# A change to a kernel

A Trainium2 kernel in raw Bass. Each change is traced through the code before it is run; then its result is given, and at the end why.

## The inputs

From the reference program:

~~~python
D_MODEL = 1024
BATCH = 1
SEQ = 512
DEPTH = 1
D_MIX = D_MODEL
D_GROUP = D_MIX // 4
HEAD_DIM = 64
N_HEADS = D_GROUP // HEAD_DIM
Q_BLOCK = 128
RWKV_LORA = 32
CONV_WIDTH = 4
LRU_C = 8.0
RMS_EPS = 1e-6
GN_EPS = 64e-5
N_RWKV_SHIFT = 3 * D_GROUP + 2 * RWKV_LORA
N_IN = 14 * D_GROUP + N_HEADS + 2 * RWKV_LORA
DEPTH_2 = 2
GRID_W = 64
CTX_LEN = 256
N_MIXERS = 4
GROUP_W = D_MODEL // N_MIXERS
MIX_W = N_MIXERS * GROUP_W
N_FOURIER = GROUP_W // HEAD_DIM
N_DIFF = GROUP_W // HEAD_DIM
DIFF_QK = HEAD_DIM // 2
DIFF_V = HEAD_DIM
N_NA = GROUP_W // HEAD_DIM
NA_KH_MAX = 8
NA_KW = 16
N_GMLP = GROUP_W // HEAD_DIM
CHUNK = 128
D_FF = 2816
CONV_W = 3
ROPE_BASE = 10000.0
EPS = 1e-6
IN_W = GROUP_W + 3 * GROUP_W + 3 * GROUP_W + 2 * GROUP_W
_drawn_inputs = setup_inputs
def setup_inputs(seed=0):
    out = dict(first_inputs(seed))
    for name, value in second_inputs(seed + 1).items():
        if name != "x":
            out[name + "_2"] = value
    return out
def setup_inputs(seed=0):
    import zlib
    import numpy as np
    out = dict(_drawn_inputs(seed))
    spreads = {}
    factors = {'rwkv_w2': 8.0,
     'rwkv_a0': 4.527,
     'rwkv_a2': 4.866,
     'rwkv_k_k': 4.205,
     'rwkv_k_a': 3.335,
     'rwkv_ln_g': 4.309,
     'rwkv_ln_b': 8.0,
     'lru_b_a': 8.0,
     'lru_b_x': 8.0,
     'g_mix_2': 8.0,
     'g_ffn_2': 6.663,
     'diff_qn_2': 8.0,
     'diff_kn_2': 8.0,
     'diff_lam_2': 8.0,
     'diff_subln_2': 64.0,
     'na_qn_2': 8.0,
     'na_kn_2': 8.0,
     'na_rpb_2': 64.0,
     'gmlp_norm_2': 8.0,
     'gmlp_b_2': 8.0,
     'ffn_conv_b_2': 7.089}
    for name, (base, spread) in spreads.items():
        noise = np.random.default_rng([zlib.crc32(name.encode()), seed]).standard_normal(out[name].shape)
        drawn = base * np.exp(spread * noise) if base else spread * noise
        out[name] = jnp.asarray(drawn.astype(out[name].dtype))
    for name, factor in factors.items():
        out[name] = (out[name] * factor).astype(out[name].dtype)
    return out
~~~

## The kernel

This version passes the check below. Parts that the changes do not touch are left out, as marked.

~~~python
from contextlib import ExitStack
import numpy as np
import concourse.bass as bass
from concourse import mybir
F32 = mybir.dt.float32
F32R = mybir.dt.float32r
ALU = mybir.AluOpType
ACT = mybir.ActivationFunctionType
AX = mybir.AxisListType.X
ds = bass.ds
P = 128
D = 1024
KD = D // P
S = 512
C = 256
NT = S // P
CT = C // P
MT = NT + CT
G = 256
H = 4
HD = 64
# ... lines 22 to 27 left out
PAD = 4
# ... lines 29 to 35 left out
ORDER = (LX, LX + 1, MISC, RK, RK + 1, RR, RR + 1, RV, RV + 1, GATE + 6, GATE + 7, FQ, FQ + 1,
# ... lines 37 to 67 left out
DK, DQ, NK, NQ, FO = 0, 2, 4, 6, 8
# ... lines 69 to 109 left out
        self.sem = ctx.enter_context(nc.semaphore(name))
        self.n = 0
        self.base = 0
    def up(self, instruction, by=1):
        instruction.then_inc(self.sem, by)
        self.n += by
        return self.n
def start_phase(K):
    for s in K.signals.values():
        s.base = s.n
# ... lines 120 to 141 left out
    K.met.n = goal
    start_phase(K)
def arena(K, ctx, name, shape, dtype=F32):
    K.serial += 1
    return ctx.enter_context(K.nc.sbuf_tensor(f"{name}_{K.serial}", shape, dtype))
# ... lines 147 to 153 left out
def const(K, name, rows=slice(0, P)):
# ... lines 155 to 159 left out
def prm(K, name, col=0, n=1, rows=slice(0, P)):
    a = PRM[name][0] + col
    return K.prm[rows, a:a + n]
def row(K, name, first=0, n=G):
# ... lines 164 to 194 left out
        rstd_ready.up(act.activation(rstd, rstd, ACT.Exp, scale=-0.5))
# ... lines 196 to 224 left out
def finish_norm(K, src, dst, parts, t, rstd, extra=None):
# ... lines 226 to 231 left out
        for n, (c0, w, _, _, total, ready, _) in enumerate(parts):
# ... lines 233 to 237 left out
        for _ in range(4):
            pe.matmul(K.ps[5][:, :], const(K, "ones"), table, start=True, stop=True)
    @K.block.scalar
    def _(act):
        exp_and_log(act)
        for n, (c0, w, _, _, _, _, eps) in enumerate(parts):
            act.wait_ge(stat.sem, stat.base + n + 1)
            link(act, K.act_step, act.activation(rstd[:, c0:c0 + w], banks[n][:, 0:w], ACT.Ln, bias=eps[:, 0:1],
                                                 scale=1.0 / D))
            rstd_ready.up(act.activation(rstd[:, c0:c0 + w], rstd[:, c0:c0 + w], ACT.Exp, scale=-0.5))
        if extra is not None:
            act.wait_ge(stat.sem, stat.base + len(parts) + 1)
            link(act, K.act_step, act.activation(extra[2], K.ps[7][:, :], ACT.Ln, bias=K.eps[:, 0:1], scale=1.0 / D))
            K.signals["extra_rstd"].up(act.activation(extra[2], extra[2], ACT.Exp, scale=-0.5))
        for n, (c0, w, _, shift, _, _, _) in enumerate(parts):
# ... lines 253 to 259 left out
        for n, (c0, w, gain, shift, _, _, _) in enumerate(parts):
# ... lines 261 to 272 left out
def split_moving(K, src, dst, w, units=range(KD)):
# ... lines 274 to 284 left out
def split_high(K, act, i, j, guard=True):
# ... lines 286 to 289 left out
    act.copy(K.w_high[:, q % 2], K.ring[:, q % RING]).then_inc(K.high_split.sem, 1)
def split_low(K, dve, i, j):
    q = K.unit + j
    dve.wait_ge(K.high_split.sem, i * RING + (K.high_split.n + j))
    dve.tensor_tensor(K.w_low[:, q % 2], K.ring[:, q % RING], K.w_high[:, q % 2].bitcast(F32),
                      ALU.subtract).then_inc(K.unit_used.sem, 1)
# ... lines 296 to 298 left out
        split_high(K, act, 0, 0, guard=False)
# ... lines 300 to 312 left out
def in_turns(eng, count, body, last_apart=False):
# ... lines 314 to 328 left out
def unit_part(K, pe, q, j, moving, s, pace=None, order=range(KD)):
    bank, a, b = ((j, 0, S), (4 + j, S, S + C))[s]
# ... lines 331 to 333 left out
        mm = three_products(pe, K.ps[bank][:, 0:b - a], weights(K, q, k), tuple(m[:, k, a:b] for m in moving),
                            n == 0, n == KD - 1)
    return mm
def project(K, count, with_ctx, evac_main, evac_ctx, moving, waits=None, paired=False, gather=None, beside=None,
# ... lines 338 to 340 left out
    first = K.unit
# ... lines 342 to 427 left out
def softmax_attention(K, items, neg_lam=None, beside=None, dve_beside=None, act_beside=None,
# ... lines 429 to 435 left out
    with ExitStack() as ctx:
# ... lines 437 to 451 left out
        def _(pe):
# ... lines 453 to 463 left out
            def paired_scores(t):
                if t >= 3:
                    pe.wait_ge(exped.sem, exped.base + t - 2)
                parts = [items[t + e]["scores"][0] for e in range(2)]
# ... lines 468 to 508 left out
        def _(dve):
            def maxima(t):
                kw, bias = items[t]["kw"], items[t]["bias"]
# ... lines 512 to 543 left out
        def _(act):
            def exponentials(t):
# ... lines 546 to 548 left out
                for c in range(n_comp):
                    act.wait_ge(max_ready.sem, max_ready.base + t * n_comp + c + 1)
                    exped.up(act.activation(probs[:, t % depth, c, 0:kw], score_tile(t, c, 0, kw), ACT.Exp,
                                            bias=neg_max[:, t, c:c + 1], accum_out=row_sum[:, t, c:c + 1]))
# ... lines 553 to 605 left out
def finish_recurrence(K, p, recurrent, small):
    y, spare, v_tok, bonus = recurrent
    stats, stats2 = small(672, NT * H), small(688, NT * H)
# ... lines 609 to 687 left out
def stick_breaking_attention(K, ctx, p, v, out, parts):
# ... lines 689 to 702 left out
    def _(pe):
# ... lines 704 to 711 left out
        def sums(n):
# ... lines 713 to 716 left out
            bank = K.ps[2 + n % 2]
# ... lines 718 to 748 left out
    def _(act):
        def soft(n):
# ... lines 751 to 758 left out
            link(act, K.act_step, act.activation(e[:, n % 2, t * P:S], e[:, n % 2, t * P:S], ACT.Exp,
                                                 scale=-1.0))
            zed.up(act.activation(e[:, n % 2, t * P:S], e[:, n % 2, t * P:S], ACT.Ln, bias=K.one[:, 0:1]))
        def weigh(n):
            h, t = steps[n]
            act.wait_ge(diff.sem, diff.base + n + 1)
            part = w[:, h % 2, t, t * P:S]
# ... lines 766 to 779 left out
        split_high(K, act, 0, 0, guard=False)
# ... lines 781 to 784 left out
    def _(dve):
        def soft(n):
# ... lines 787 to 790 left out
            part = sp[h % 2][t][:, t * P:S]
            link(dve, K.dve_step, dve.scalar_tensor_tensor(part, z[:, n % 2, t * P:S], 0.0,
                                                           e[:, n % 2, t * P:S], ALU.max, ALU.add))
            part = sp[h % 2][t][:, t * P:t * P + P]
# ... lines 795 to 833 left out
def recur_and_project(K, pairs, p, v, h, scratch, small):
# ... lines 835 to 867 left out
    M_BANK, T_BANK, W_BANK = (6, 2), (0, 3), (2, 0)
# ... lines 869 to 890 left out
    def first_high(act, n):
# ... lines 892 to 894 left out
        act.copy(K.w_high[:, n % 2], K.ring[:, q % RING]).then_inc(K.high_split.sem, 1)
    def first_low(dve, n):
# ... lines 897 to 899 left out
        dve.tensor_tensor(K.w_low[:, n % 2], K.ring[:, q % RING], K.w_high[:, n % 2].bitcast(F32),
                          ALU.subtract).then_inc(K.unit_used.sem, 1)
# ... lines 902 to 910 left out
    def _(pe):
        filler = [N_STEADY, 0]
        K.pairs_modulated, K.mods_summed, K.mods_copied = 0, sig["mods_summed"], sig["mods_copied"]
# ... lines 914 to 1017 left out
        def level_m(g, lev, b):
# ... lines 1019 to 1024 left out
            for hd, (e, i) in enumerate(heads):
                to = K.ps[M_BANK[b]][:, hd * HD:hd * HD + HD]
# ... lines 1027 to 1055 left out
        def advance(c):
# ... lines 1057 to 1072 left out
            for e, i in heads:
                to = K.ps[6][row64(e), i * HD:i * HD + HD]
                pe.matmul(to, b_tok[:, c, hcol(e, i)], u[:, hcol(e, i)], start=True, stop=False)
                pe.matmul(to, k_tok[:, c, hcol(e, i)], v_tok[:, c, hcol(e, i)], start=False, stop=True)
            for e, i in heads:
                to = K.ps[2 + e][:, P * 2 + i * HD:P * 2 + i * HD + HD]
# ... lines 1079 to 1120 left out
    def _(dve):
# ... lines 1122 to 1218 left out
        def take_products(c):
# ... lines 1220 to 1225 left out
            both = lambda ap: ap.rearrange("p e i t -> p (e i) t")
# ... lines 1227 to 1315 left out
    def _(act):
# ... lines 1317 to 1393 left out
        def finish(j):
            act.wait_ge(K.unit_done.sem, done(j))
            to, bank = p[:, ORDER[j], PAD:PAD + S], bank_of(j)[:, :]
# ... lines 1397 to 1438 left out
    K.unit = K.unit_used.n = FIRST_ENTRIES
    K.high_split.n = N1T + len(ORDER)
# ... lines 1441 to 1444 left out
    for _ in range(min(n, MOD_PAIRS - K.pairs_modulated)):
# ... lines 1446 to 1473 left out
        mm = pe.matmul(K.ps[6][:, j * MOD_ROWS:(j + 1) * MOD_ROWS], K.mods_by_row[:, which, j * P:j * P + P],
                       const(K, "fold"), start=True, stop=True)
    return mm
def take_modulations(K, dve, which):
    first, groups = ((0, MOD_PASS[0]), (MOD_PASS[0], MOD_PASS[1]))[which]
    bias = prm(K, "b_ada", 0, 2 * 6 * KD)
# ... lines 1480 to 1491 left out
    for layer in range(2):
# ... lines 1493 to 1498 left out
def modulated_norm(K, layer, which, with_ctx, h, t, rstd, sums, gain=None, eps=None, extra=None):
    shift = 3 * KD * which
    parts = []
# ... lines 1502 to 1505 left out
    base = K.signals["low_ready"].n
# ... lines 1507 to 1516 left out
def norm_steps(K, layer, p, jobs, names, block, width, bank, sq, rs):
    squared, summed, inv, done = (K.signals[n] for n in ("square", "stat", "rstd", "normed"))
    first = jobs[0][0]
# ... lines 1520 to 1531 left out
    def root(act, n, step):
# ... lines 1533 to 1536 left out
        link(act, step, act.activation(rs[:, n % 2, 0:w], bank(n)[:, 0:w], ACT.Ln, bias=K.eps[:, 0:1],
                                       scale=1.0 / width))
        inv.up(act.activation(rs[:, n % 2, 0:w], rs[:, n % 2, 0:w], ACT.Exp, scale=-0.5))
    def scale(dve, n):
# ... lines 1541 to 1544 left out
    return square, total, root, scale
def token_projections(K, layer, ctx_out, p, v, uv, moving, rope, swapped_sin, sq, rs):
    tile_done, tile_out, ctx_tile_out, done = (K.signals[n] for n in ("tile_done", "tile_out", "ctx_tile_out", "normed"))
    swapped, roped, rope_loaded = (K.signals[n] for n in ("swapped", "roped", "loaded_tables"))
    first, base = K.unit, K.unit_done.base
    counts = (MT, MT if ctx_out else NT)
    jobs = job_parts(DK, ctx_out)
    square, total, root, scale = norm_steps(K, layer, p, jobs, ("dkn", "dqn"), "block32", 32,
# ... lines 1553 to 1555 left out
    def _(pe):
        step = 0
        for b, tiles in enumerate(counts):
            for j in range(4):
                q = first + 4 * b + j
                pe.wait_ge(K.unit_used.sem, q + 1)
                for m in range(tiles):
# ... lines 1563 to 1566 left out
                    for kk in range(2):
                        k, c = 2 * j + kk, slice(kk * S, kk * S + S)
# ... lines 1569 to 1572 left out
                    elif j == 3:
                        tile_done.up(mm)
                    n, r = (step - 1) // 2, (step - rope_first) // 4
                    if step % 2 and n < len(jobs):
                        total(pe, n)
                    if step >= rope_first and (step - rope_first) % 4 == 0 and r < 4:
# ... lines 1579 to 1584 left out
                    step += 1
    @K.block.vector
    def _(dve):
        step = 0
        for b, tiles in enumerate(counts):
            for j in range(4):
                split_low(K, dve, 0, 4 * b + j + 1)
                for m in range(tiles):
                    n, r = step // 2, (step - rope_first) // 4
                    if step % 2 == 0 and n < len(jobs):
                        square(dve, n)
                    if step % 2 and 0 <= n - 1 < len(jobs):
                        scale(dve, n - 1)
                    if step >= rope_first and (step - rope_first) % 4 == 0 and r < 4:
# ... lines 1599 to 1609 left out
                    step += 1
    @K.block.scalar
    def _(act):
        exp_and_log(act)
        step, tile_count = 0, 0
        for b, tiles in enumerate(counts):
            for j in range(4):
                split_high(K, act, 0, 4 * b + j + 1)
                for m in range(tiles):
                    n = (step - 1) // 2
                    if step % 2 and n < len(jobs):
                        root(act, n, K.act_step)
                    step += 1
            for m in range(0 if b else NT, tiles):
# ... lines 1624 to 1627 left out
                if b:
                    act.activation(uv[:, m, :], K.ps[m][:, :], ACT.Gelu_apprx_tanh)
                else:
                    ctx_tile_out.up(act.copy(v[:, m, :], K.ps[m][:, :]))
# ... lines 1632 to 1634 left out
def differential_attention(K, layer, ctx_out, p, v, y, h, sq, rs):
    items = []
    for tiles, key_tiles, key0 in ((range(NT), range(MT), 0), (range(NT, MT), range(NT, MT), S))[:1 + ctx_out]:
        kw = len(key_tiles) * P
        for hd in range(H):
            for m in tiles:
                scores = []
                for c in range(2):
                    first_row = 64 * (hd % 2) + 32 * c
                    r, i = slice(first_row, first_row + 32), hd // 2
# ... lines 1645 to 1647 left out
                items.append(dict(scores=scores, kw=kw, tiles=key_tiles, bias=None,
                                  v=lambda t, hd=hd: v[:, t, hd * HD:hd * HD + HD], out=y[:, m, hd * HD:hd * HD + HD]))
    lat_done, bank_free, squared = (K.signals[n] for n in ("lat_done", "bank_free", "square"))
    first, done_base = K.unit, K.unit_done.base
    pieces = [(j, s) for j in range(6) for s in range(2 if j < 2 or ctx_out else 1)]
    jobs = job_parts(NK, ctx_out)
    n_pieces, n_jobs = len(pieces), len(jobs)
    bank = K.ps[7]
    square, total, root, scale = norm_steps(K, layer, p, jobs, ("nkn", "nqn"), "block64", 64, lambda n: bank, sq, rs)
    def two_parts(j):
        return j < 2 or ctx_out
# ... lines 1659 to 1664 left out
    def pe_beside(pe, t):
        if t < n_pieces:
# ... lines 1667 to 1670 left out
            if t:
                pe.wait_ge(bank_free.sem, bank_free.base + t)
            for k in range(KD):
                mm = three_products(pe, bank[:, 0:b - a], weights(K, first + j, k), tuple(x[:, k, a:b] for x in h),
# ... lines 1675 to 1679 left out
        elif t < n_pieces + n_jobs:
            pe.wait_ge(bank_free.sem, bank_free.base + t)
            total(pe, t - n_pieces)
    def dve_beside(dve, t):
        if t < n_pieces:
            j, s = pieces[t]
            if s == 0:
                wait_piece(dve, t)
                if NK + j in (NQ, NQ + 1):
                    bank_free.up(dve.tensor_copy(in_blocks(p[:, NK + j, 0:S]),
                                                 bank[:, :].rearrange("p (r b c) -> p r b c", b=NT, c=16)))
                else:
                    bank_free.up(dve.tensor_copy(p[:, NK + j, 0:S], bank[:, :]))
                split_low(K, dve, 0, j + 1)
        if t == n_pieces - 1:
            dve.wait_ge(bank_free.sem, bank_free.base + n_pieces)
        if 0 <= t - n_pieces - 1 < n_jobs:
            scale(dve, t - n_pieces - 1)
        if 0 <= t - n_pieces + 1 < n_jobs:
            square(dve, t - n_pieces + 1)
    def act_beside(act, t):
        if t < n_pieces:
            j, s = pieces[t]
            if s == 0:
                split_high(K, act, 0, j + 1)
            else:
                wait_piece(act, t)
                bank_free.up(act.copy(p[:, NK + j, S:S + C], bank[:, 0:C]))
        elif t < n_pieces + n_jobs:
# ... lines 1709 to 1715 stand in the diff
            for m in tiles:
                for hd in (2 * pair, 2 * pair + 1):
                    r = slice(64 * (hd % 2), 64 * (hd % 2) + HD)
                    local = [] if m >= NT else [(m - 1) % NT, m]
                    keys = [(column_tile(p[r, NK + pair, 0:S], tile), n * P, P) for n, tile in enumerate(local)]
                    keys.append((p[r, NK + pair, S:S + C], len(local) * P, C))
                    q = p[r, NQ + pair, m * P:m * P + P]
                    items.append(dict(
# ... lines 1724 to 1730 stand in the diff
    n_tiles = MT if ctx_out else NT
    parts = [(0, NT, S)] + ([(NT, MT, C)] if ctx_out else [])
    uses = [("features", 0, 0, 0), ("features", 0, 0, 2), ("tokens", 0, 0, 0),
            ("features", 1, 0, 0), ("features", 1, 0, 2), ("tokens", 1, 0, 0)]
    if ctx_out:
        uses += [("features", 0, 1, 0), ("tokens", 0, 1, 0), ("features", 1, 1, 0), ("tokens", 1, 1, 0)]
    uses += [("gate", hd, 0, 0) for hd in range(H)]
    uses += [("turn_uv", u, part, 0) for u in range(2) for part in range(len(parts))]
    uses += [("turn_y", u, part, 0) for u in range(2) for part in range(len(parts))]
    def heads(ap):
        return ap.rearrange("p m (h d) -> p m h d", d=HD)
    def per_head(ap):
        return ap.unsqueeze(2).to_broadcast([P, H, HD])
    def pe_beside(pe, t):
        if t >= len(uses):
            return
        kind, n, part, tile = uses[t]
        first, last, w = parts[part]
        if t == 0:
            pe.wait_ge(K.signals["moved"].sem, K.signals["moved"].n)
            pe.wait_ge(K.loaded_late.sem, K.loaded_late.n)
            pe.wait_ge(K.signals["loaded_tables"].sem, K.signals["loaded_tables"].n)
        pe.wait_ge(bank_free.sem, bank_free.base + t)
        if kind == "features":
            for e in range(2):
                c0 = (first + tile + e) * P
# ... lines 1757 to 1767 stand in the diff
            mm = pe.matmul(bank[:, 0:n_tiles * HD], ws[:, n], uv[:, 0:n_tiles, G + n * HD:G + n * HD + HD],
                           start=True, stop=True)
        else:
            src = uv if kind == "turn_uv" else y
            if kind == "turn_y" and n == part == 0:
                pe.wait_ge(y_summed.sem, y_summed.base + 1 + n_tiles)
            for m in range(first, last):
                mm = pe.transpose(bank[:, (m - first) * P:(m - first) * P + P], src[:, m, n * P:n * P + P],
                                  const(K, "ident"))
        bank_up.up(mm)
    def dve_beside(dve, t):
        if t == 1:
            dve.wait_ge(uv_squared.sem, uv_squared.base + 1)
            uv_summed.up(dve.tensor_reduce(stats[:, 0, 0:n_tiles, :], heads(squares[:, 0:n_tiles, :]), AX, ALU.add))
        if t == 3:
            dve.wait_ge(y_squared.sem, y_squared.base + 1)
            y_summed.up(dve.tensor_reduce(stats[:, 1, 0:n_tiles, :], heads(squares[:, 0:n_tiles, :]), AX, ALU.add))
        if 2 <= t < 2 + n_tiles:
            m = t - 2
            if m == 0:
                dve.wait_ge(uv_rstd.sem, uv_rstd.base + 1)
            x = uv[:, m, G:2 * G]
            xh = x.rearrange("p (h d) -> p h d", d=HD)
            link(dve, K.dve_step, dve.tensor_tensor(xh, xh, per_head(stats[:, 0, m, :]), ALU.mult))
            uv_summed.up(dve.tensor_tensor(x, x, row(K, "gmlp_g", layer * G), ALU.mult))
        if 5 <= t < 5 + n_tiles:
            m = t - 5
            if m == 0:
                dve.wait_ge(y_rstd.sem, y_rstd.base + 1)
            xh = y[:, m, :].rearrange("p (h d) -> p h d", d=HD)
            y_summed.up(dve.tensor_tensor(xh, xh, per_head(stats[:, 1, m, :]), ALU.mult))
        if t >= len(uses):
# ... lines 1800 to 1810 stand in the diff
                uv[:, 0:n_tiles, c], bank[:, 0:n_tiles * HD].rearrange("p (m d) -> p m d", d=HD),
                prm(K, "gmlp_b", layer * H + n), uv[:, 0:n_tiles, c], ALU.add, ALU.mult))
        elif kind == "turn_uv":
            bank_free.up(dve.tensor_copy(p[:, DQ + n, first * P:first * P + w], bank[:, 0:w]))
        else:
            bank_free.up(dve.tensor_scalar(p[:, DK + n, first * P:first * P + w], bank[:, 0:w], prm(K, "subln", layer),
                                           None, ALU.mult))
    def act_beside(act, t):
        if t == 0:
            uv_squared.up(act.activation(squares[:, 0:n_tiles, :], uv[:, 0:n_tiles, G:2 * G], ACT.Square))
        for at, summed, rstd, n in ((1, uv_summed, uv_rstd, 0), (3, y_summed, y_rstd, 1)):
            if t == at:
                act.wait_ge(summed.sem, summed.base + 1)
                st = stats[:, n, 0:n_tiles, :]
                link(act, K.act_step, act.activation(st, st, ACT.Ln, bias=K.eps[:, 0:1], scale=1.0 / HD))
                rstd.up(act.activation(st, st, ACT.Exp, scale=-0.5))
        if t == 2:
# ... lines 1828 to 1838 stand in the diff
    conv, gate_done = K.signals["conv"], K.signals["silu"]
    spans = [(0, S)] + ([(S, C)] if with_ctx else [])
    first = K.unit
    wc = PRM["conv_w2"][0] + layer * 3 * 44
    bc = PRM["conv_b2"][0] + layer * 44
    TURNS = 2 * KF // RING
    with ExitStack() as ctx:
        hid = arena(K, ctx, "hidden", [P, KF, S + C])
        inner = ctx.enter_context(ExitStack())
        h = arena_pair(K, inner, "h", [P, KD, S + C])
        t_late = arena(K, inner, "conv_out", [P, 2, S + C])
        with ExitStack() as early:
            t_early = arena(K, early, "conv_out", [P, 2, S + C])
        mv = (arena_pair(K, inner, "hidden_part", [P, 2, S + C]), tuple(x[:, 0:2, :] for x in h))
# ... lines 1853 to 1860 left out
        def _(pe):
            def unit(i, j):
# ... lines 1863 to 1870 left out
                elif opening and j == 1 and with_ctx:
# ... lines 1872 to 1882 left out
        def _(act):
# ... lines 1884 to 1887 left out
            def unit(i, j):
# ... lines 1889 to 1891 left out
                if isinstance(i, int) and (i, j) == (TURNS - 1, 2):
                    act.wait_ge(K.conv_step.sem, products + 10 * i + 5)
                    act.copy(mv[0][0][:, :, 0:W], hidden(0)).then_inc(high_ready.sem, 1)
            in_turns(act, 2 * KF, unit, True)
            split_high(K, act, TURNS - 1, RING + 1)
            act.copy(mv[1][0][:, :, 0:W], hidden(1)).then_inc(high_ready.sem, 1)
        @K.block.vector
        def _(dve):
            def convolve(i, j):
# ... lines 1901 to 1906 left out
                for tap in range(3):
                    if tap:
                        dve.wait_ge(K.conv_step.sem, i * STEPS + (K.conv_step.base + at + tap))
                    for n, (c0, w) in enumerate(spans):
                        bank = K.ps[4 * n + j]
                        if tap == 0:
                            ins = dve.tensor_scalar(t(j, c0, c0 + w), bank[:, 0:w], column(wc + 44), column(bc),
                                                    ALU.mult, ALU.add)
                        else:
                            to, src = (1, 0) if tap == 1 else (0, 1)
                            part = t(j, c0 + to, c0 + to + w - 1)
                            ins = dve.scalar_tensor_tensor(part, bank[:, src:src + w - 1], column(wc + 88 * (tap - 1)), part,
                                                           ALU.mult, ALU.add)
                    ins.then_inc(conv.sem if tap == 2 else K.conv_step.sem, 1)
                last = isinstance(i, int) and i == TURNS - 1
                if last and j == 3:
# ... lines 1923 to 1929 left out
                if last and j == 2:
# ... lines 1931 to 1935 left out
            def low_part(n):
                dve.wait_ge(high_ready.sem, ahead_high + n + 1)
                dve.tensor_tensor(mv[n][1][:, :, 0:W], hidden(n), mv[n][0][:, :, 0:W].bitcast(F32),
                                  ALU.subtract).then_inc(low_ready.sem, 1)
# ... lines 1940 to 1949 left out
        first, half, more = K.unit, KF // 2, layer == 0
# ... lines 1951 to 1991 left out
        def _(act):
            def each(i, j, n):
                if j > 1:
                    act.wait_ge(K.unit_done.sem, i * RING + (K.unit_done.base + j - 1))
                    act.copy(mv[j % 2][0][:, :, 0:W], hidden(n)).then_inc(high_ready.sem, 1)
                if j and (more or j + 1 < KF):
                    split_high(K, act, i, j + 1)
            def squares(n):
                if n >= 3:
                    act.wait_ge(gathered.sem, gathered.base + n - 2)
                for c0, w, s, done in ((0, S, 0, put), (S, C, 1, ctx_put)):
                    act.wait_ge(done.sem, done.base + n + 1)
                    to = K.sums[:, c0:c0 + w] if n == 0 else sq[:, n % 2, c0:c0 + w]
                    square.up(act.activation(to, K.xT[:, n, c0:c0 + w], ACT.Square))
# ... lines 2006 to 2023 left out
        def _(dve):
            def each(i, j, n):
                if j > 1:
                    dve.wait_ge(high_ready.sem, i * RING + (high_ready.base + j + 1))
                    dve.tensor_tensor(mv[j % 2][1][:, :, 0:W], hidden(n), mv[j % 2][0][:, :, 0:W].bitcast(F32),
                                      ALU.subtract).then_inc(low_ready.sem, 1)
                if j and (more or j + 1 < KF):
                    split_low(K, dve, i, j + 1)
            def wait_out(a, o, done, count):
                if o < 3 or (with_ctx and done is out_done):
                    dve.wait_ge(done.sem, done.base + count * a + o + 1)
# ... lines 2035 to 2047 left out
            def add(n, s):
# ... lines 2049 to 2052 left out
                to = K.sums[:, c0:c0 + w]
# ... lines 2054 to 2095 left out
SIGNALS = ("met", "act_step", "dve_step", "conv_step", "unit_used", "loaded_late", "unit_done", "high_split",
# ... lines 2097 to 2103 left out
           "uv_rstd", "z_ready", "mods_summed", "mods_copied", "loaded_tables", "loaded_rest", "stored")
N_UNITS = N1F + N1T + KD + MOD_UNITS + 2 * (N2F + 8 + KD + 44 + 22)
def build(nc, dram):
    with ExitStack() as ctx:
        K = Kit()
        K.nc, K.serial, K.unit = nc, 0, 0
        K.signals = {n: Signal(nc, ctx, n) for n in SIGNALS}
        K.met, K.unit_used, K.loaded_late = (K.signals[n] for n in ("met", "unit_used", "loaded_late"))
        K.unit_done, K.high_split = K.signals["unit_done"], K.signals["high_split"]
        K.act_step, K.dve_step, K.conv_step = (K.signals[n] for n in ("act_step", "dve_step", "conv_step"))
        K.slot_full = [Signal(nc, ctx, f"slot_full{j}") for j in range(RING)]
        K.na_values = nc.dram_tensor("na_values", (S, G), F32).ap()
        K.w_units, K.lru_w_dram, K.lora_dram = dram["w_units"], dram["lru_w"], dram["lora"]
        sb = lambda name, shape: ctx.enter_context(nc.sbuf_tensor(name, shape, F32))
        K.psum = ctx.enter_context(nc.psum_tensor("psum", [P, 8 * S], F32))
        K.ps = [K.psum[:, j * S:(j + 1) * S] for j in range(8)]
        K.ring = sb("ring", [P, RING, KD * P])
        K.xT = sb("xT", [P, KD, S + C])
        K.w_high, K.w_low = arena_pair(K, ctx, "unit", [P, 2, KD * P])
        K.cst = sb("constants", [P, width(CONST)])
        K.prm = sb("parameters", [P, NPRM])
        K.rows = sb("row_parameters", [P, NROW - ROWS_FIRST])
        K.sums = sb("sums", [P, S + C])
        K.final = sb("final", [P, 2, KD])
        K.x_slice = [K.signals[f"x_slice{n}"] for n in range(4)]
        K.mods = sb("mods", [P, 2, 6 * KD, 2])
        K.gains = sb("gains", [P, 2, 2, 2, KD])
        scal = sb("scalars", [P, 8])
        K.eps, K.gn_eps, K.one, K.half, K.minus_half, K.eps_squared = (scal[:, j:j + 1] for j in range(6))
        K.neg_lam = scal[:, 6:8]
        first = ctx.enter_context(ExitStack())
        K.cst_first = arena(K, first, "constants_first", [P, width(CONST_FIRST)])
        K.rows_first = arena(K, first, "row_parameters_first", [P, ROWS_FIRST])
        K.cond = arena(K, first, "cond", [P, KD, 2 * MOD_ROWS - 2])
        K.mods_by_row = arena(K, first, "mods_by_row", [P, 2, S])
        K.block = ctx.enter_context(nc.Block())
        loaded, K.loaded_rest = K.signals["loaded"], K.signals["loaded_rest"]
        @K.block.scalar
        def _(act):
            for n in range(4):
                K.x_slice[n].up(act.dma_start(K.xT[:, 2 * n:2 * n + 2, 0:S], dram["x"][:, 2 * n:2 * n + 2]), 16)
            for dst, src in ((K.cst[:, :], dram["constants"]), (K.prm[:, :], dram["parameters"])):
# ... lines 2146 to 2156 left out
        K.unit_done.n = 1
        meet(K)
        @K.block.gpsimd
        def _(pool):
# ... lines 2161 to 2163 left out
            for dst, src in ((K.cst_first[:, :], dram["constants_first"]),
                             (K.rows[:, :], dram["row_parameters"][:, ROWS_FIRST:]),
                             (K.rows_first[:, :], dram["row_parameters"][:, 0:ROWS_FIRST])):
                K.loaded_rest.up(pool.dma_start(dst, src), 16)
        sums, plain = first_block(K, dram)
        first.close()
        second_block(K, dram, sums, plain)
TILE_ORDER = (4, 5, 6, 7, 0, 1, 2, 3)
def first_block(K, dram):
    with ExitStack() as ctx:
        p = arena(K, ctx, "p", [P, N1F, PAD + S])
        v = arena(K, ctx, "v", [P, NT, 2 * G])
        main = lambda first, n: p[:, first:first + n, PAD:PAD + S]
        scratch = K.xT[:, :, :].rearrange("p k s -> p (k s)").rearrange("p (n s) -> p n s", s=S)
        small = lambda at, n, rows=slice(0, P): K.sums[rows, at:at + n]
        with ExitStack() as room:
            pairs = [arena(K, room, n, [P, 2, S]) for n in (
                "log_decay", "cum_log_decay", "rate", "kk", "rwkv_t0", "rwkv_t1", "rwkv_t2")]
            with ExitStack() as inner:
                h = arena_pair(K, inner, "h", [P, KD, S])
# ... lines 2184 to 2186 left out
            y = arena(K, room, "y", [P, NT, G])
            forgetting_attention(K, p, v[:, :, 0:G], y, gated(p, 0), recurrent, small)
        @K.block.gpsimd
        def _(pool):
            for dst, src in ((K.xT[:, :, 0:S], dram["x"]), (K.xT[:, :, S:S + C], dram["ctx"])):
                K.signals["x_again"].up(pool.dma_start(dst, src), 16)
        parts = arena_pair(K, ctx, "y", [P, KD, S])
        x_again, main_free, added = (K.signals[n] for n in ("x_again", "main_free", "added"))
        pace = K.signals["low_ready"].n
        with ExitStack() as room:
            stick_breaking_attention(K, room, p, v[:, :, G:2 * G], gated(p, 1), parts)
        lat_squares, plain_squares, ctx_squares = (arena(K, ctx, "squares", [P, 2, w]) for w in (S, S, C))
        plain = arena(K, ctx, "plain_sum", [P, S])
# ... lines 2200 to 2205 left out
        def add_to_x(dve, u, bank):
            x = at_unit(K.xT, u, 0, S)
            return dve.tensor_tensor(x, x, bank[:, :], ALU.add)
# ... lines 2209 to 2213 left out
        project(K, KD, False, add_to_x, None, parts, (pace,), gather=gather, end=False, order=TILE_ORDER,
                beside=lambda dve, n: finish_modulation(K, dve) if n == 0 else None)
    return [(K.sums[:, 0:S], added.n - 2), (K.sums[:, S:S + C], added.n)], (plain[:, :], added.n - 1)
def gated(p, group):
    def put(dve, u, psum, r=slice(0, P), c=slice(0, S)):
# ... lines 2219 to 2225 left out
def second_block(K, dram, sums, plain):
    for layer in range(2):
        sums = mixers(K, layer, layer == 0, dram, sums, plain if layer == 0 else None)
        sums = feed_forward(K, layer, layer == 0, sums, dram["out"])
def mixers(K, layer, ctx_out, dram, sums, plain):
    late, tables = K.loaded_late, K.signals["loaded_tables"]
    with ExitStack() as ctx:
        p = arena(K, ctx, "p", [P, N2F, S + C])
        v = arena(K, ctx, "v", [P, MT, 4 * P])
        uv = arena(K, ctx, "uv", [P, MT, 4 * P])
        y = arena(K, ctx, "y", [P, MT, G])
        sq = arena(K, ctx, "head_squares", [P, 2, S])
        rs = arena(K, ctx, "head_rstd", [P, 2, S])
        inner = ctx.enter_context(ExitStack())
        h = arena_pair(K, inner, "h", [P, KD, S + C])
        with ExitStack() as rope_room:
            rope = arena(K, rope_room, "rope", [P, 2, S])
            swapped_sin = arena(K, rope_room, "swapped_sin", [P, 2, S])
# ... lines 2244 to 2250 left out
            def _(pool):
                pool.wait_ge(stat.sem, stat.n)
                tables.up(pool.dma_start(rope[:, :, :], dram["rope"]), 16)
# ... lines 2254 to 2259 left out
            def feature(first):
                return (lambda dve, u, bank: dve.tensor_copy(at_unit(p, u + first, 0, S), bank[:, :]),
                        lambda act, u, bank: act.copy(at_unit(p, u + first, S, S + C), bank[:, 0:C]))
            if ctx_out:
# ... lines 2264 to 2266 left out
                project(K, 2, False, *feature(DQ), h)
            token_projections(K, layer, ctx_out, p, v, uv, h, rope, swapped_sin, sq, rs)
        moved, values = K.signals["moved"], v[:, 0:NT, G:2 * G]
        @K.block.gpsimd
        def _(pool):
            for e in range(2):
                for tile in range(NT):
                    for at, c0, n in ((0, 8 + 16 * tile, 16),) if tile < 3 else ((0, 0, 8), (8, 56, 8)):
                        to = K.na_values.rearrange("(t m e c) f -> c t e m f", t=NT, m=NT, e=2)[at:at + n, tile, e]
                        moved.up(pool.dma_start(to, v[e * HD + c0:e * HD + c0 + n, 0:NT, G:2 * G]), 16)
            pool.wait_ge(moved.sem, moved.n)
            moved.up(pool.dma_start(values, K.na_values.rearrange("(t p) f -> p t f", p=P)), 16)
        all_projected = K.unit_done.base + 6
# ... lines 2280 to 2295 stand in the diff
        start_phase(K)
        @K.block.vector
        def _(dve):
# ... lines 2299 to 2305 stand in the diff
            return dve.tensor_copy(p[:, NK + u, 0:S].rearrange("p (r b c) -> p r b c", b=NT, c=16), in_blocks(psum))
        to_feature_major(K, y2, range(NT), put_blocks)
        if ctx_out:
            to_feature_major(K, y2, range(NT, MT), put_unit(NK, S))
        inner.close()
        h = arena_pair(K, ctx, "y", [P, KD, S + C])
        def lat(dve, u, bank):
            x = at_unit(K.xT, u, 0, S)
            m = K.mods[:, layer, ds(u + 2 * KD, 1), 0:1].rearrange("p a b -> p (a b)")
            return dve.scalar_tensor_tensor(x, bank[:, :], m, x, ALU.mult, ALU.add)
        def cnt(dve, u, bank):
            x = at_unit(K.xT, u, S, S + C)
            return dve.scalar_tensor_tensor(x, bank[:, 0:C], K.mods[:, layer, u + 2 * KD, 1:2], x, ALU.mult, ALU.add)
        split_moving(K, p, h, S + C if ctx_out else S, (FO, FO + 1, DK, DK + 1, NK, NK + 1, DQ, DQ + 1))
        main_free, ctx_free, added = (K.signals[n] for n in ("main_free", "ctx_free", "added"))
        squares = v[:, :, :].rearrange("p m f -> p (m f)")[:, 0:2 * (S + C)].rearrange("p (n c) -> p n c", n=2)
        one = lambda n: 1.0
        gather = [(K.sums[:, 0:S], squares[:, :, 0:S], lambda n: K.xT[:, n, 0:S], one, main_free),
                  (K.sums[:, S:S + C], squares[:, :, S:S + C], lambda n: K.xT[:, n, S:S + C], one, ctx_free)][:1 + ctx_out]
        project(K, KD, ctx_out, lat, cnt, h, (K.signals["low_ready"].base,) * 2, gather=gather, end=False)
    if ctx_out:
# ... lines 2327 to 2329 left out
    return max(b for _, b in table.values())
def constant_tables():
    tables = [np.zeros((P, width(x)), np.float32) for x in (CONST, CONST_FIRST)]
# ... lines 2333 to 2349 left out
    put("head_row", head_row.reshape(P, -1))
    put("head_pair", i // 64 == np.arange(2)[None, :])
    put("fold", i % MOD_ROWS == np.arange(MOD_ROWS)[None, :])
    level = np.zeros((P, LEVELS, P))
    for n in range(LEVELS):
        level[:, n] = (i // 2 ** n == j // 2 ** n + 1) & (i // 2 ** n % 2 == 1)
    half = lambda m: np.concatenate([m[:HD, :HD], m[HD:, HD:]])
    put("level", np.concatenate([half(level[:, n]) for n in range(LEVELS - 1)], axis=1))
    put("level0_t", half(level[:, 0].T))
    put("ident_half", half(np.eye(P)))
    put("chunk_keep", np.arange(S)[None, :] % CH != 0)
    d = np.arange(HD)
    angle = 2 * np.pi * np.outer(d, d) / HD
    two = lambda m: np.kron(np.eye(2), m)
    put("dft64", np.concatenate([two(np.cos(angle)), -two(np.sin(angle))], axis=1))
    return tables
# ... lines 2366 to 2373 stand in the diff
    angle = np.concatenate([(t // 64)[None, :] * freqs[:, None], (t % 64)[None, :] * freqs[:, None]])
    full = np.tile(angle, (8, 1))
    return np.stack([np.cos(full), np.sin(full)], axis=1).astype(np.float32)
def tile_units(w):
    n = w.shape[1] // P
    return w.reshape(KD, P, n, P).transpose(2, 1, 0, 3).reshape(n, P, KD * P)
def token_units(w):
    return w.reshape(4, 2, P, S).transpose(0, 2, 1, 3).reshape(4, P, 2 * S)
def down_units(w):
    w = w.reshape(KF // 2, 2, P, 2, 4, P)
    return w.transpose(3, 0, 2, 1, 4, 5).reshape(KF, P, 8 * P)
def lay_out(a):
    cols = lambda w, at, n: w[:, at:at + n]
# ... lines 2387 to 2392 left out
    blocks.update(rr=cols(w1, rw, g), rk=cols(w1, rw + g, g), rv=cols(w1, rw + 2 * g, g))
    blocks["misc"] = np.concatenate([cols(w1, rw + 3 * g, 2 * R), cols(w1, at["ff"], H),
                                     np.zeros((D, P - 2 * R - H), np.float32)], axis=1)
    units = [token_units(np.concatenate([blocks["fv"], blocks["sv"]], axis=1))]
    units.append(tile_units(np.concatenate([blocks[n] for n in (
        "lx", "misc", "rk", "rr", "rv", "lg", "fq", "fk", "sq", "sk", "fg", "sg", "rg")], axis=1)))
    units = np.concatenate(units)
    mods = np.concatenate([token_units(cols(a["w_ada_2"][l], n, S)) for l in range(2) for n in range(0, 6 * D, S)])
    units = [units[n:n + 1] if kind == "unit" else mods[2 * n:2 * n + 2] for kind, n in FIRST_STREAM]
    units += [mods[2 * len(PAIR_AT):], tile_units(a["w_out"][0])]
    for l in range(2):
        w = a["w_in_2"][l]
        fo, dq, dk, dv, nq, nk, nv, gu, gv = (cols(w, n * g, g) for n in range(9))
        units.append(tile_units(np.concatenate([dk, dq], axis=1)))
        units += [token_units(np.concatenate(both, axis=1)) for both in ((dv, nv), (gu, gv))]
        units.append(tile_units(np.concatenate([nk, nq, fo], axis=1)))
        units.append(tile_units(a["w_out_2"][l]))
        up = a["ffn_up_2"][l].reshape(D, 2, KF, P).transpose(0, 2, 1, 3).reshape(D, 2 * FF)
        units += [tile_units(up), down_units(a["ffn_down_2"][l])]
    w_units = np.concatenate(units)
    prm_table = np.zeros((P, NPRM), np.float32)
    def put(name, values, col=0):
        f = PRM[name][0] + col
        v = np.asarray(values).reshape(-1, P)
# ... lines 2417 to 2424 left out
    put("mu", np.concatenate([a["rwkv_mu"][0], np.zeros(64, np.float32)]))
# ... lines 2426 to 2430 left out
    row_table = np.concatenate([a["rwkv_ln_g"][0], a["rwkv_ln_b"][0],
                                a["gmlp_norm_2"].ravel(), a["diff_lam_2"].ravel()])
    row_table = np.ascontiguousarray(np.broadcast_to(row_table, (P, NROW)))
    lru_w = np.zeros((P, 4, P), np.float32)
    for n, src in enumerate(("lru_w_a", "lru_w_x")):
# ... lines 2436 to 2438 left out
    lora = np.concatenate([a["rwkv_w2"][0], a["rwkv_a2"][0]])
# ... lines 2440 to 2443 left out
    bias = np.zeros((P, 2, H, 3, 2 * P), np.float32)
    for kind, block in enumerate((0, 1, 3)):
        q_row, q = (x[:, None] for x in place(np.arange(16 * block, 16 * block + 16)))
        k_row, k = (np.concatenate(x)[None, :] for x in zip(*(place(shifted[t]) for t in ((block - 1) % 4, block))))
# ... lines 2448 to 2450 left out
        bias[:, :, :, kind] = np.where(inside, entry, np.float32(NEG)).transpose(2, 0, 1, 3)
    constants, constants_first = constant_tables()
    tokens = lambda x: np.ascontiguousarray(x.reshape(-1, KD, P).transpose(2, 1, 0))
    return {
        "x": tokens(a["x"][0]), "ctx": tokens(a["ctx_2"][0]), "w_units": w_units,
        "constants": constants, "constants_first": constants_first, "parameters": prm_table, "row_parameters": row_table,
        "lru_w": lru_w.reshape(P, -1), "lora": np.ascontiguousarray(lora), "dft": dft_table(), "rope": rope_table(),
        "gmlp_ws": np.ascontiguousarray(a["gmlp_ws_2"].transpose(3, 0, 1, 2)),
        "na_bias": bias,
    }
def kernel(**inputs):
# ... lines 2462 to 2465 left out
    dram = {n: nc.dram_tensor(f"in_{n}", v.shape, F32, kind="ExternalInput").ap() for n, v in arrays.items()}
    dram["out"] = nc.dram_tensor("out_x", (P, KD, S), F32, kind="ExternalOutput").ap()
    build(nc, dram)
    r = run_bass_kernel_spmd(nc, [{f"in_{n}": v for n, v in arrays.items()}], core_ids=[0])
    out = r.results[0]["out_x"]
    return out.transpose(2, 1, 0).reshape(1, S, D)
~~~

## The check

Each version is built for the chip and then run in the instruction-level simulator with its race detector on. The run must end, and the outputs must be finite and agree with the reference within bounds. A version can fail by a data race, a semaphore race, a deadlock, NaN or inf, wrong values, a read of memory that it has not written, or a refusal by the build. The simulator fills memory that was never written with NaN and refuses most reads of bytes that still belong to an earlier tile. The race detector takes semaphore waits and drains, with what follows from them, as order. Queue order serves between TensorE's matmuls and transposes, except in the row-tile case below; on another engine it does not order a compute instruction's write after an earlier compute instruction's read, whatever the distance. It also counts as data races, when nothing orders them, two engines on one PSUM bank and 32-partition quadrant, reads included; two matmuls from different row tiles of one tiling mode into one bank and quadrant; and two Pool instructions in which different Q7 cores both read or both write the same 16 partitions, the cores being counted from each operand's start partition. A wait on an engine's compute instruction covers its earlier compute instructions. Most reads of SBUF or PSUM bytes last written under another tensor's name are refused, padding included.

## Change 1, to the kernel above

~~~diff
--- before.py
+++ after.py
@@ -1709,7 +1709,7 @@
             root(act, t - n_pieces, bank_free)
     softmax_attention(K, items, K.neg_lam[:, layer:layer + 1], pe_beside, dve_beside, act_beside, end=False)
     used_units(K, 6, True)
-def neighbourhood_attention(K, layer, ctx_out, p, v, uv, y, y2, z, bias, dft, ws, squares, stats):
+def neighbourhood_attention(K, layer, ctx_out, p, v, uv, y, y2, z, odd, bias, dft, ws, squares, stats):
     items = []
     for tiles in (range(NT), range(NT, MT))[:1 + ctx_out]:
         for pair in range(H // 2):
@@ -1724,7 +1724,7 @@
                         scores=[[[(q, *part)] for part in keys]], kw=len(local) * P + C, tiles=[*local, NT, NT + 1],
                         bias=None if m >= NT else bias[:, hd, (0, 1, 1, 2)[m], :],
                         v=lambda t, hd=hd: v[:, t, G + hd * HD:G + hd * HD + HD], out=y2[:, m, hd * HD:hd * HD + HD]))
-    bank_up, bank_free = K.signals["bank_up"], K.signals["bank_free"]
+    bank_up, bank_free, z_ready = (K.signals[n] for n in ("bank_up", "bank_free", "z_ready"))
     y_squared, y_summed, y_rstd, uv_squared, uv_summed, uv_rstd = (K.signals[n] for n in (
         "y_squared", "y_summed", "y_rstd", "uv_squared", "uv_summed", "uv_rstd"))
     bank = K.ps[7]
@@ -1757,11 +1757,11 @@
                 mm = pe.matmul(bank[:, e * 2 * P:(e + 1) * 2 * P], p[:, FO + n, c0:c0 + P], const(K, "dft64"),
                                start=True, stop=True)
         elif kind == "tokens":
-            count = last - first
-            for e in range(count):
-                for q in range(2):
-                    mm = pe.matmul(bank[:, 0:w], z[:, e, q * P:q * P + P], dft[:, q, e, 0:S:S // w],
-                                   start=(e == 0 and q == 0), stop=(e == count - 1 and q == 1))
+            count, middle, step = last - first, w // 2, S // w
+            cosines, sines = slice(0, S // 2 + 1, step), slice(S // 2 + step, S, step)
+            for q, (c, to) in enumerate(((cosines, bank[:, 0:middle + 1]), (sines, bank[:, middle + 1:w]))):
+                for e in range(count):
+                    mm = pe.matmul(to, z[:, e, q * P:q * P + P], dft[:, e, c], start=(e == 0), stop=(e == count - 1))
         elif kind == "gate":
             if n == 0:
                 pe.wait_ge(uv_summed.sem, uv_summed.base + 1 + n_tiles)
@@ -1800,11 +1800,17 @@
             return
         kind, n, part, tile = uses[t]
         first, last, w = parts[part]
+        dve.wait_ge(bank_up.sem, bank_up.base + t + 1)
         if kind == "tokens":
-            return
-        dve.wait_ge(bank_up.sem, bank_up.base + t + 1)
-        if kind == "features":
-            bank_free.up(dve.tensor_copy(z[:, tile:tile + 2, :], bank[:, :].rearrange("p (t f) -> p t f", f=2 * P)))
+            to, middle = p[:, FO + n, first * P:first * P + w], w // 2
+            even, sine_part = bank[:, 1:middle], odd[:, 0:middle - 1]
+            dve.tensor_copy(to[:, 0:middle + 1:middle], bank[:, 0:middle + 1:middle])
+            dve.wait_ge(z_ready.sem, z_ready.base + 1 + n + 2 * part)
+            dve.tensor_tensor(to[:, 1:middle], even, sine_part, ALU.add)
+            bank_free.up(dve.tensor_tensor(to[:, w - 1:middle:-1], even, sine_part, ALU.subtract))
+        elif kind == "features":
+            bank_free.up(dve.tensor_scalar(z[:, tile:tile + 2, :], bank[:, :].rearrange("p (t f) -> p t f", f=2 * P),
+                                           float((w * HD) ** -0.5), None, ALU.mult))
         elif kind == "gate":
             c = slice(n * HD, n * HD + HD)
             bank_free.up(dve.scalar_tensor_tensor(
@@ -1828,11 +1834,9 @@
             act.wait_ge(K.signals["put"].sem, K.signals["put"].base)
             y_squared.up(act.activation(squares[:, 0:n_tiles, :], y[:, 0:n_tiles, :], ACT.Square))
         if t < len(uses) and uses[t][0] == "tokens":
-            _, n, part, _ = uses[t]
-            first, last, w = parts[part]
+            w = parts[uses[t][2]][2]
             act.wait_ge(bank_up.sem, bank_up.base + t + 1)
-            bank_free.up(act.activation(p[:, FO + n, first * P:first * P + w], bank[:, 0:w], ACT.Identity,
-                                        scale=float((w * HD) ** -0.5)))
+            z_ready.up(act.copy(odd[:, 0:w // 2 - 1], bank[:, w // 2 + 1:w]))
     softmax_attention(K, items, None, pe_beside, dve_beside, act_beside, slots=4, follows=K.signals["normed"])
 def feed_forward(K, layer, with_ctx, sums, out):
     W = S + C if with_ctx else S
@@ -2280,16 +2284,17 @@
         differential_attention(K, layer, ctx_out, p, v, y, h, sq, rs)
         inner.close()
         inner = ctx.enter_context(ExitStack())
-        dft = arena(K, inner, "dft", [P, 2, NT, S])
+        dft = arena(K, inner, "dft", [P, NT, S])
         bias = arena(K, inner, "bias", [P, H, 3, 2 * P])
         ws = arena(K, inner, "gmlp_ws", [P, H, P])
         z = arena(K, inner, "fourier_z", [P, NT, 2 * P])
+        odd = arena(K, inner, "fourier_odd", [P, S // 2])
         y2 = arena(K, inner, "y2", [P, MT, G])
         stats = arena(K, inner, "head_stats", [P, 2, MT, H])
         @K.block.gpsimd
         def _(pool):
             pool.wait_ge(K.unit_done.sem, all_projected)
-            late.up(pool.dma_start(dft[:, :, :, :], dram["dft"]), 16)
+            late.up(pool.dma_start(dft[:, :, :], dram["dft"]), 16)
             for table, src in ((ws[:, :, :], dram["gmlp_ws"][:, layer]),
                                (bias[:, :, :, :], dram["na_bias"][:, layer])):
                 tables.up(pool.dma_start(table, src), 16)
@@ -2299,7 +2304,7 @@
             dve.wait_ge(tables.sem, tables.n)
         with ExitStack() as room:
             squares = arena(K, room, "squares", [P, MT, G])
-            neighbourhood_attention(K, layer, ctx_out, p, v, uv, y, y2, z, bias, dft, ws, squares, stats)
+            neighbourhood_attention(K, layer, ctx_out, p, v, uv, y, y2, z, odd, bias, dft, ws, squares, stats)
         def put_unit(first, c0):
             return lambda dve, u, psum: dve.tensor_copy(p[:, first + u, c0:c0 + psum.shape[1]], psum)
         def put_blocks(dve, u, psum):
@@ -2366,8 +2371,8 @@
 def dft_table():
     n = np.arange(S)
     angle = 2 * np.pi * (np.outer(n, n) % S) / S
-    both = np.stack([np.cos(angle), np.sin(angle)])
-    return np.ascontiguousarray(both.reshape(2, NT, P, S).transpose(2, 0, 1, 3)).astype(np.float32)
+    both = np.concatenate([np.cos(angle)[:, 0:S // 2 + 1], np.sin(angle)[:, 1:S // 2]], axis=1)
+    return np.ascontiguousarray(both.reshape(NT, P, S).transpose(1, 0, 2)).astype(np.float32)
 def rope_table():
     freqs = 10000.0 ** (-np.arange(8, dtype=np.float32) / 8)
     t = np.arange(S)
~~~

### Trace

1. Diff by hunk.
 - Signature of `neighbourhood_attention`: gains `odd`. `z_ready` is fetched from the existing signals.
 - PE "tokens": cosine columns go to `bank[:, 0:middle + 1]` and sine columns to `bank[:, middle + 1:w]`, with bank = `K.ps[7]`.
 - DVE: "tokens" now waits on `bank_up`, copies two columns, waits on `z_ready`, then adds and subtracts into `p[:, FO + n]`. "features" scales as it evacuates to `z`.
 - ACT "tokens": copies the sine half of the bank into `odd` and raises `z_ready`. It no longer raises `bank_free`.
 - `mixers`: `dft` becomes [P, NT, S], `odd` [P, 256] is added, and the DMA and the call follow.
 - `dft_table`: cosines 0..256, then sines 1..255.

2. Table and shapes. `both` has 257 + 255 = 512 columns and 512 rows, and `reshape(NT, P, S).transpose(1, 0, 2)` gives [128, 4, 512]. That equals `dft`, and the DMA into `dft[:, :, :]` matches. Per partition, `dft` falls from 16384 to 8192 bytes and `odd` adds 1024, so the phase uses less room.

3. Do the PE slices pick the right frequencies?
 - For w = 512: middle = 256 and step = 1. `cosines` = 0:257 has 257 columns for bank 0:257. `sines` = 257:512 has 255 columns for bank 257:512.
 - For w = 256: middle = 128 and step = 2. `cosines` = 0:257:2 has 129 columns, k = 0, 2, ..., 256. `sines` starts at 258; column 257 holds k = 1, so 258 holds k = 2. It runs to 510 (k = 254), 127 columns for bank 129:256.
 - Rows e = 0, 1 carry tokens 0..255, so the angle nk/512 at even k is the 256-point transform. The frequencies hold.

4. Do the two accumulation groups in one bank spoil each other? The q loop is outermost. For w = 512, four cosine matmuls run with start at e = 0 and stop at e = 3, and then four sine matmuls. The second start clears the written bits of the whole bank, but the Trainium skill's PSUM page says that only bits are cleared, not data. The cosine group takes no further matmul, so its sums stay. Each fp32 output fits in the one 2 KiB bank. This is sound.

5. Arithmetic. `dft64` is [cos, -sin], so z's q = 1 half is already -xS. Then out[k] = even + odd and out[w - k] = even - odd.
 - `to[:, 1:middle]`, `bank[:, 1:middle]` and `odd[:, 0:middle - 1]` each have 255 elements at w = 512.
 - `to[:, w - 1:middle:-1]` runs 511 down to 257, also 255, paired with k = 1..255.
 - `to[:, 0:middle + 1:middle]` is {0, 256}, the two columns without a sine.
 - The factor `(w * HD) ** -0.5` is now applied once, on the way into `z`, with w from the same part. Values agree.

6. Are the new operands legal? Each `tensor_tensor` has one PSUM input (`even`) and one SBUF input (`sine_part`), within the limit of one tensor input from PSUM. Outputs are fp32 in SBUF. The output step of -1 is an element step in the free dimension; how the builder parses the reversed slice is not printed, and the ISA form carries a step, so no fault is shown.

7. Semaphore counts. `z_ready` rises in token order: (n, part) = (0,0), (1,0), (0,1), (1,1) are 1, 2, 3, 4. The wait `1 + n + 2 * part` gives 1, 2, 3, 4. `bank_free` still gets one increment per use, now from DVE. PE waits for `bank_free.base + t` before use t, as before. The counts close.

8. Is `odd` overwritten while DVE reads it? The next ACT copy waits for a later `bank_up`. PE raised that after `bank_free`, which rides on the last DVE subtract and covers the earlier add. Closed. The same chain holds for `z`: the next features write waits for a `bank_up` behind the token matmuls that read `z`.

9. Who touches bank 7 at a token use? Take t = 2, uses[2] = ("tokens", 0, 0, 0).
 - PE: the last sine matmul raises `bank_up` to base + 3.
 - ACT: `act.wait_ge(bank_up.sem, bank_up.base + t + 1)`, then `act.copy(odd[:, 0:255], bank[:, 257:512])`, then `z_ready` up.
 - DVE: `dve.wait_ge(bank_up.sem, bank_up.base + t + 1)`, then `dve.tensor_copy(to[:, 0:middle + 1:middle], bank[:, 0:middle + 1:middle])`, and only then `dve.wait_ge(z_ready.sem, ...)`.
 Both engines are released by the same value and read bank 7 on all four quadrants. The columns are disjoint, but the skill's PSUM page counts a collision by bank and quadrant, ScalarE read against VectorE read included. The check counts it as well.

10. Could some other wait order DVE's copy before ACT's? That `tensor_copy` carries no increment. ACT would have to wait on a later DVE instruction, yet every later one sits behind the `z_ready` wait, which needs ACT's copy itself. Such an order would be a deadlock, so it cannot be the rescue.

11. Could ACT's copy come before DVE's? DVE would need, before its copy, a wait on something at or after ACT's copy.
 - In `dve_beside(2)` the printed wait is `uv_rstd`, raised in `act_beside(1)`, earlier than the copy.
 - At t = 5 (tokens, n = 1), `y_rstd` was raised in `act_beside(3)`, again earlier.
 - At t = 7 and t = 9 with context, the only printed wait there is `bank_up`.
 The interleaving inside `softmax_attention` is partly left out. The printed `exped` and `max_ready` chains tie item t to its own stage and do not show a wait reaching past `act_beside(t)`.

12. The add and subtract read the bank after `z_ready`, so they are ordered behind ACT. Only the two-column copy stands outside that order.

13. Weighing. Table, shapes, flags, counts and reuse all close. The fault is DVE's two-column read of bank 7 placed ahead of the `z_ready` wait, while ACT reads the same bank on the same release. Nothing printed orders the pair, and the first instance is at t = 2 in layer 0. The forecast is a data race from a PSUM bank conflict; the residual doubt is the unseen interleaving and the reversed slice.

Verdict before the run: it fails with a data race (chance of passing: 10 in 100).

### Result

The version failed with a data race.

~~~text
PsumBankConflict: PSUM bank conflict (core 0): Activation READ(psum) and the earlier DVE READ(psum) both use PSUM bank 7, partitions 0-31, and nothing orders them: the earlier instruction is DVE instruction #739 and engine Activation is only synchronized with DVE instructions through #736.
Prior Instruction I-7167 : DVE TensorCopy wait:S[bank_up]>=5 out=[dt.float32@p_33_set+6144:[[7680, 128], [256, 2]]] in=[dt.float32@psum_set+3584:[[4096, 128], [256, 2]]] 
Current Instruction I-7447 : ACT TensorCopy wait:S[bank_up]>=5 out=[dt.float32@fourier_odd_53_set:[[256, 128], [1, 255]]] in=[dt.float32@psum_set+3841:[[4096, 128], [1, 255]]]  update:S[z_ready]++1
~~~

## Trying a fix

Step 9 found it: DVE's two-column `tensor_copy` (I-7167) and ACT's copy into `odd` (I-7447) both wait for `bank_up` >= 5 and read bank 7 unordered. DVE's `z_ready` wait must precede that copy; it already orders the later reads.

~~~diff
--- before.py
+++ after.py
@@ -1805,6 +1805,6 @@
             to, middle = p[:, FO + n, first * P:first * P + w], w // 2
             even, sine_part = bank[:, 1:middle], odd[:, 0:middle - 1]
+            dve.wait_ge(z_ready.sem, z_ready.base + 1 + n + 2 * part)
             dve.tensor_copy(to[:, 0:middle + 1:middle], bank[:, 0:middle + 1:middle])
-            dve.wait_ge(z_ready.sem, z_ready.base + 1 + n + 2 * part)
             dve.tensor_tensor(to[:, 1:middle], even, sine_part, ALU.add)
             bank_free.up(dve.tensor_tensor(to[:, w - 1:middle:-1], even, sine_part, ALU.subtract))
~~~

All three DVE reads of bank 7 now follow ACT's read, and `bank_free` on the last one still holds PE back until they are done. No count or space changes. ACT's copy needs only `bank_up`, so no new wait cycle arises that the later `z_ready` wait did not already have. What remains is a second fault hidden behind the first, in the left-out interleaving, the reversed slice or the reuse of bytes by `odd`. Chance of passing: 88 in 100.

The patched version passed the check.

The pass confirms that the new position of the `z_ready` wait orders DVE's two-column copy behind ACT's read, and the check found no second fault behind the first; the patched version was not run on a chip. The patch cures the fault. It gives up only the chance for that small copy to run beside ACT's copy, which the shared bank forbids, and keeps the whole change.

## Why change 1 failed

The deciding rule is in the check's text and the Trainium skill's PSUM page: two engines collide by bank and 32-partition quadrant, two reads included, so disjoint columns do not help. Before the change, `if kind == "tokens":` with its `return` kept DVE off the bank at these uses, leaving ACT its only reader.

A chip is exposed too: that page reports `PSUM_COLLISION` and mostly wrong data for overlapping ScalarE and VectorE reads. Whether these short reads overlap in time was not run.

The trace in hindsight. The forecast was right, and by the real cause. Step 9 decided it, and steps 10 and 11 examined the possible orders in either direction.

Recounting gives 16384 bytes falling to 8192 for `dft`, 1024 for `odd`, 257 + 255 columns, 129 + 127 at w = 256, and `z_ready` targets 1, 2, 3, 4. The failing message's 255-element read fits w = 512, and its `bank_up` value of 5 fits t = 2 with a base of 2.

Step 11 leaned partly on left-out lines of `softmax_attention`; the message settles that they give no order. Step 6 left the reversed slice open; the patched version keeps it and passes.

To carry over. When a change makes a second engine read or write a PSUM bank, check that each of its accesses, even a two-column copy, is ordered before or after every access of the other engine to the same bank and 32-partition quadrant, because disjoint columns there still collide.
